# A change to a kernel

A Trainium2 kernel in raw Bass. Each change is traced through the code before it is run; then its result is given, and at the end why.

## The inputs

From the reference program:

~~~python
D_MODEL = 1024
BATCH = 1
SEQ = 512
DEPTH = 1
CTX_LEN = 256
GRID_W = 64
N_MOD = 6
POOL_WINDOWS = (2, 4, 8, 16)
N_POOL_GROUPS = len(POOL_WINDOWS)
POOL_GROUP_DIM = D_MODEL // 8
D_POOL = N_POOL_GROUPS * POOL_GROUP_DIM
HEAD_DIM = 64
N_HEADS = D_MODEL // HEAD_DIM
D_RWKV = N_HEADS * HEAD_DIM
N_DIR = 2
LORA_W = 64
LORA_A = 64
LORA_G = 128
SHORT_CONV = 3
D_CONV = 3 * D_RWKV + N_DIR * LORA_W + N_DIR * LORA_A + LORA_G
N_BRANCHES = 2
D_IN = D_POOL + D_CONV + N_BRANCHES * D_MODEL
GN_EPS = 64e-5
RMS_EPS = 1e-6
DECAY_OFFSET = 0.5
N_GROUPS = 4
EXPERTS_PER_GROUP = 8
N_EXPERTS = N_GROUPS * EXPERTS_PER_GROUP
TOP_K = 2
D_EXPERT = D_MODEL // 4
kernel_name = 'hybrid_pool_rwkv7_hmoe_dit'
_drawn_inputs = setup_inputs
def setup_inputs(seed: int = 0) -> dict:
    key = jax.random.key(seed)
    ks = iter(jax.random.split(key, 40))
    L = DEPTH
    def nrm(shape, scale):
        return jax.random.normal(next(ks), shape, jnp.float32) * scale
    conv_base = jnp.array([0.25, 0.5, 0.25], jnp.float32)[None, :, None]
    return {
        'x': nrm((BATCH, SEQ, D_MODEL), 1.0),
        'c': nrm((BATCH, D_MODEL), 1.0),
        'ctx': nrm((BATCH, CTX_LEN, D_MODEL), 1.0),
        'c_ctx': nrm((D_MODEL,), 1.0),
        'ada_w': nrm((L, D_MODEL, N_MOD * D_MODEL), 0.5 * D_MODEL ** -0.5),
        'ada_b': nrm((L, N_MOD * D_MODEL), 0.02),
        'norm_gains': 1.0 + nrm((L, 4, D_MODEL), 0.05),
        'w_in': nrm((L, D_MODEL, D_IN), D_MODEL ** -0.5),
        'conv_w': conv_base + nrm((L, SHORT_CONV, D_CONV), 0.05),
        'pool_w': nrm((L, N_POOL_GROUPS, POOL_GROUP_DIM, POOL_GROUP_DIM), POOL_GROUP_DIM ** -0.5),
        'pool_scale': 1.0 + nrm((L, D_POOL), 0.05),
        'pool_proj': nrm((L, D_POOL, D_MODEL), D_POOL ** -0.5),
        'w0': jax.random.uniform(next(ks), (L, N_DIR, D_RWKV), jnp.float32, -6.0, 0.0),
        'w2': nrm((L, N_DIR, LORA_W, D_RWKV), 0.1),
        'a0': nrm((L, N_DIR, D_RWKV), 0.5),
        'a2': nrm((L, N_DIR, LORA_A, D_RWKV), 0.1),
        'g2': nrm((L, LORA_G, D_RWKV), LORA_G ** -0.5),
        'k_k': 0.85 + nrm((L, D_RWKV), 0.05),
        'k_a': 1.0 + nrm((L, D_RWKV), 0.05),
        'r_k': nrm((L, N_HEADS, HEAD_DIM), 0.1),
        'lnx_w': 1.0 + nrm((L, D_RWKV), 0.05),
        'lnx_b': nrm((L, D_RWKV), 0.02),
        'rwkv_proj': nrm((L, D_RWKV, D_MODEL), D_RWKV ** -0.5),
        'w_out': nrm((L, D_MODEL, D_MODEL), D_MODEL ** -0.5),
        'router_group_w': nrm((L, D_MODEL, N_GROUPS), D_MODEL ** -0.5),
        'router_group_b': nrm((L, N_GROUPS), 0.01),
        'router_expert_w': nrm((L, D_MODEL, N_EXPERTS), D_MODEL ** -0.5),
        'router_expert_b': nrm((L, N_EXPERTS), 0.01),
        'expert_w_gate': nrm((L, N_EXPERTS, D_MODEL, D_EXPERT), D_MODEL ** -0.5),
        'expert_w_up': nrm((L, N_EXPERTS, D_MODEL, D_EXPERT), D_MODEL ** -0.5),
        'expert_w_down': nrm((L, N_EXPERTS, D_EXPERT, D_MODEL), D_EXPERT ** -0.5),
    }
def setup_inputs(seed=0):
    import zlib
    import numpy as np
    out = dict(_drawn_inputs(seed))
    spreads = {}
    factors = {'lnx_b': 3.52}
    for name, (base, spread) in spreads.items():
        noise = np.random.default_rng([zlib.crc32(name.encode()), seed]).standard_normal(out[name].shape)
        drawn = base * np.exp(spread * noise) if base else spread * noise
        out[name] = __import__('jax').numpy.asarray(drawn.astype(out[name].dtype))
    for name, factor in factors.items():
        out[name] = (out[name] * factor).astype(out[name].dtype)
    return out
~~~

## The kernel

This version passes the check below. Parts that the changes do not touch are left out, as marked.

~~~python
from contextlib import ExitStack
import concourse.bass as bass
import numpy as np
from concourse import mybir
F32 = mybir.dt.float32
U32 = mybir.dt.uint32
I32 = mybir.dt.int32
ALU = mybir.AluOpType
ACT = mybir.ActivationFunctionType
AX = mybir.AxisListType
ds = bass.ds
P = 128
D = 1024
KT = D // P
SEQ, CTX = 512, 256
TOK = CTX + SEQ
HD = 64
C = 64
CTX_CHUNKS, LAT_CHUNKS = CTX // C, SEQ // C
CHUNKS = CTX_CHUNKS + LAT_CHUNKS
# ... lines 21 to 31 left out
MASKS = ["ident", "heads", "eye", "before", "ones", "both", "both_back"]
# ... lines 33 to 36 left out
    same = (r // HD) == (c // HD)
# ... lines 38 to 46 left out
    rows = SEQ // GRID_W
# ... lines 48 to 62 left out
        self.sem, self.names = sem, names
        self.at = {n: k + 1 + len(names) for k, n in enumerate(names)}
# ... lines 65 to 67 left out
    def done(self, name, ins):
        assert self.names[self.next % len(self.names)] == name, (name, self.names[self.next % len(self.names)])
        self.next += 1
        ins.then_inc(self.sem, 1)
# ... lines 72 to 75 left out
    sb = lambda n, s: ctx.enter_context(nc.sbuf_tensor(n, s, F32))
# ... lines 77 to 80 left out
        sb = lambda n, s, d=F32: ctx.enter_context(nc.sbuf_tensor(n, s, d))
        sem = lambda n: ctx.enter_context(nc.semaphore(n))
# ... lines 83 to 86 left out
        lhs = sb("clhs", [P, KT, P])
# ... lines 88 to 90 left out
        first = sb("mod_first", [P, 2 * D])
        acc = sb("mod_acc", [P, NR, 512])
        rest = g["hT"][:, :, :].rearrange("p k t -> p (k t)")[:, 0:NR * 512].rearrange("p (n c) -> p n c", n=NR)
        ps = [ctx.enter_context(nc.psum_tensor(f"mod_ps{k}", [P, 512], F32)) for k in range(4)]
# ... lines 95 to 98 left out
        turned, stored = sem("turned"), sem("mod_stored")
# ... lines 100 to 182 left out
        sb = lambda n, s, d=F32: ctx.enter_context(nc.sbuf_tensor(n, s, d))
        sem = lambda n: ctx.enter_context(nc.semaphore(n))
# ... lines 185 to 189 left out
        root, normed, turned, evac = sem("root"), sem("normed"), sem("x_turned"), sem("x_evac")
# ... lines 191 to 228 left out
        sb = lambda n, s, d=F32: ctx.enter_context(nc.sbuf_tensor(n, s, d))
        sem = lambda n: ctx.enter_context(nc.semaphore(n))
        w = sb("lr_w", [P, 3, KT, P])
        y = sb("lr_y", [P, 3, TOK])
        ps = [[ctx.enter_context(nc.psum_tensor(f"lr_ps{j}{k}", [P, 512], F32)) for k in range(2)] for j in range(3)]
# ... lines 234 to 289 left out
def prepare(nc, g, I):
    with ExitStack() as ctx:
        sb = lambda n, s, d=F32: ctx.enter_context(nc.sbuf_tensor(n, s, d))
        sem = lambda n: ctx.enter_context(nc.semaphore(n))
# ... lines 294 to 303 left out
        kd, bb = sb("pr_kd", [P, 2, TOK]), sb("pr_bb", [P, TOK])
        k_ka, k_rest = sb("pr_kka", [P, TOK]), sb("pr_krest", [P, TOK])
        rkd = sb("pr_rkd", [P, SEQ])
        KR = sb("pr_KR", [P, 2, CHUNKS, 2, C])
        BK = sb("pr_BK", [P, 2, CHUNKS, 2, C])
        one_less = sb("pr_1ka", [P, 1])
        bank = [ctx.enter_context(nc.psum_tensor(f"pr_ps{j}", [P, 512], F32)) for j in range(8)]
# ... lines 311 to 314 left out
        pe_s, act_s, dve_s, pool_s = sem("pr_pe"), sem("pr_act"), sem("pr_dve"), sem("pr_pool")
# ... lines 316 to 320 left out
        dve_o = Order(dve_s, ["conv_k", "kraw", "conv_r", "kds", "conv_v", "cum0", "cum1", "guard", "bonus", "kk", "dec0", "dec1"])
# ... lines 322 to 328 left out
        with nc.Block() as block:
            @block.sync
            def _(sp):
# ... lines 332 to 338 left out
                def store(m, at, at_v):
                    sp.wait_ge(dve_s, dve_o.value("conv_v", m))
                    sp.dma_start(flat(g["v_dram"], at_v, NV).rearrange("(c p t) -> p c t", c=CHUNKS, p=P),
                                 v[:, :].rearrange("p (c t) -> p c t", t=C)).then_inc(vstored, 16)
# ... lines 343 to 348 left out
                with sp.Fori(0, KT // 2 - 1) as i:
                    for u in range(2):
                        m = i * 2 + u
                        at, at_v = sp.snap(i * 2 * NO + u * NO), sp.snap(i * 2 * NV + u * NV)
# ... lines 353 to 366 left out
            def _(pe):
                pe_o.start(pe)
                with pe.Fori(0, KT // 2) as i:
                    for u in range(2):
# ... lines 371 to 381 left out
                        def low(name):
                            maps, src, d, pair = low_rank[name]
# ... lines 384 to 408 left out
            def _(act):
                act_o.start(act)
                with act.Fori(0, KT // 2) as i:
                    for u in range(2):
# ... lines 413 to 415 left out
                        def tap(name, used):
                            _j, y, b, bc, q = mixed[name]
                            act.wait_ge(dve_s, dve_o.value(used, m, 1))
                            if name == "v":
                                act.wait_ge(vstored, (m + 1) * 16)
                            act.wait_ge(pe_s, pe_o.value(name, m))
# ... lines 422 to 425 left out
                        def sig(name):
                            _maps, _src, d, pair = low_rank[name]
                            y, p0 = (rate, P_A0 + d) if name[0] == "a" else (s_dec, P_W0 + d)
                            act.wait_ge(pe_s, pe_o.value(name, m))
# ... lines 430 to 437 left out
                        act.wait_ge(dve_s, dve_o.value("kraw", m))
# ... lines 439 to 442 left out
                        for d in range(2):
                            act.wait_ge(dve_s, dve_o.value(f"cum{d}", m))
                            e_in, e_out, e_prev = e_ins[:, d, :], e_outs[:, d, :], e_prevs[:, d, :]
# ... lines 446 to 448 left out
                            if d == 0:
                                act.wait_ge(dve_s, dve_o.value("guard", m))
# ... lines 451 to 454 left out
            def _(pool):
                pool_o.start(pool)
                with pool.Fori(0, KT // 2) as i:
                    for u in range(2):
                        m = i * 2 + u
                        rate = rates[:, u, :, :]
                        pool.wait_ge(dve_s, dve_o.value("kraw", m))
                        for d in range(2):
                            pool.wait_ge(act_s, act_o.value(f"sig_a{d}", m))
# ... lines 464 to 467 left out
            def _(dve):
# ... lines 469 to 477 left out
                with dve.Fori(0, KT // 2) as i:
                    for u in range(2):
# ... lines 480 to 485 left out
                        for name in ("k", "r", "v"):
# ... lines 487 to 492 left out
                            dve.wait_ge(act_s, act_o.value(f"tap_{name}", m))
                            todo = [(b, CTX, SEQ)] + ([(bc, 0, CTX)] if bc is not None else [])
                            for tap in (0, 2):
                                for s, a, n in todo:
                                    dst = y[:, a + 1:a + n] if tap == 0 else y[:, a:a + n - 1]
                                    src = s[:, 0:n - 1] if tap == 0 else s[:, 1:n]
# ... lines 499 to 508 left out
                        for d in range(2):
                            f = slice(None, None, 1 if d == 0 else -1)
                            rs = reset[:, d, :, :].rearrange("p c t -> p (c t)")
                            dve.wait_ge(act_s, act_o.value(f"sig_w{d}", m))
                            dve.tensor_tensor_scan(cum[:, d, f], rs[:, f], s_dec[:, d, f], 0.0, ALU.mult, ALU.add)
                            dve.drain()
                            dve_o.done(f"cum{d}", dve.tensor_tensor(cumx[:, d, :], cum[:, d, :], s_dec[:, d, :], ALU.subtract))
                        dve.wait_ge(pe_s, pe_o.value("norm", m))
                        for part, (a, n) in enumerate(parts):
                            last = dve.tensor_scalar(norm[:, a:a + n], PAIR[0][part][:, 0:n], 1e-24, None, ALU.max)
                        dve_o.done("guard", last)
                        dve.wait_ge(pe_s, pe_o.value("bonus", m))
                        dve_o.done("bonus", dve.tensor_tensor(g["bonus"][:, ds(mreg, 1), :], B_BONUS[:, :].unsqueeze(1), v[:, lat].unsqueeze(1), ALU.mult))
                        dve.wait_ge(act_s, act_o.value("rnorm", m))
                        dve_o.done("kk", dve.tensor_tensor(kk[:, :], kraw[:, :], norm[:, :], ALU.mult))
                        for d in range(2):
                            chunks = lambda x: x.rearrange("p (c t) -> p c t", t=C)
                            e_in, e_out, e_prev = e_ins[:, d, :], e_outs[:, d, :], e_prevs[:, d, :]
                            dve.drain()
                            dve.scalar_tensor_tensor(out=bb[:, :], in0=kk[:, :], scalar=-1.0, in1=rate[:, d, :], op0=ALU.mult, op1=ALU.mult)
                            dve.wait_ge(act_s, act_o.value(f"exp{d}", m))
                            dve.wait_ge(stored[d], (m + 1) * 32)
                            dve.tensor_tensor(KR[:, d, :, 0, :], chunks(kk[:, :]), chunks(e_prev[:, :]), ALU.mult)
# ... lines 532 to 585 stand in the diff
                NO, NV, NY = P * 2 * C, P * C, P * KT * C
                def load_pairs(dst, src, i, sem_):
                    for d in range(2):
                        c = chunk_of(d, i)
                        sp.dma_start(dst[:, d, :, :, :].rearrange("p i b t -> p i (b t)"),
                                     src[d][:, c * NO:(c + 1) * NO].rearrange("i (p n) -> p i n", p=P)).then_inc(sem_, 16)
                def load_v(i):
                    for d in range(2):
# ... lines 594 to 756 stand in the diff
    return {"w": space[:, 0:KT * 512].rearrange("p (k n) -> p k n", k=KT), "pw": sb("pl_pw", [P, 4, P]), "u": sb("pl_u", [P, SEQ // P, 512]),
            "box": space[:, KT * 512:].rearrange("p (j t n) -> p j t n", j=2, n=SEQ), "w_out": space[:, :].rearrange("p (k n) -> p k n", k=KT),
            "pw_loaded": ctx.enter_context(nc.semaphore("pl_pw_loaded")),
            "loaded": ctx.enter_context(nc.semaphore("pl_loaded")), "boxed": [ctx.enter_context(nc.semaphore(f"pl_box{j}")) for j in range(2)]}
def read_out(nc, g, I, ry, pb):
    with ExitStack() as ctx:
        sb = lambda n, s, d=F32: ctx.enter_context(nc.sbuf_tensor(n, s, d))
# ... lines 764 to 770 stand in the diff
        means = [ctx.enter_context(nc.psum_tensor(f"ro_mean{k}", [P, SEQ], F32)) for k in range(2)]
        varis = [ctx.enter_context(nc.psum_tensor(f"ro_var{k}", [P, SEQ], F32)) for k in range(4)]
        inputs = ctx.enter_context(nc.psum_tensor("ro_pool", [P, 512], F32))
        u_made, u_read = sem("ro_u_made"), sem("ro_u_read")
        loaded, y_loaded = sem("ro_loaded"), [sem(f"ro_y{k}") for k in range(2)]
        mean_s, cen_s, sq_s, var_s, rs_s, yn_s = sem("ro_means"), sem("ro_centred"), sem("ro_squared"), sem("ro_vars"), sem("ro_rstd"), sem("ro_normed")
        gate, gated = sem("ro_gates"), sem("ro_gated")
        chan = g["chan"]
        N = 2 * KT
        with nc.Block() as block:
            @block.sync
            def _(sp):
                sp.dma_start(pb["w"][:, :, :], I["w_pool"]).then_inc(pb["loaded"], 16)
# ... lines 784 to 825 left out
            def _(act):
                def read_input(t):
                    act.wait_ge(u_made, t + 1)
                    act.activation(pb["u"][:, t, :], inputs[:, :], ACT.Copy).then_inc(u_read, 1)
                read_input(0)
                read_input(1)
                for j in range(N + 2):
# ... lines 833 to 837 left out
                    if j >= 2:
                        t = j - 2
                        if t % 2 == 1:
# ... lines 841 to 846 left out
                            two = rs[:, t % 4 - 1:t % 4 + 1, :]
                            act.activation(two, two, ACT.Exp, scale=-0.5).then_inc(rs_s, 2)
# ... lines 849 to 874 left out
def pooling(nc, g, I, py, pb, next_loads):
    NT = SEQ // P
    with ExitStack() as ctx:
        sb = lambda n, s, d=F32: ctx.enter_context(nc.sbuf_tensor(n, s, d))
        sem = lambda n: ctx.enter_context(nc.semaphore(n))
        pw, u, box, boxed = pb["pw"], pb["u"], pb["box"], pb["boxed"]
        diff = sb("pl_diff", [P, 4, SEQ])
        ps = [ctx.enter_context(nc.psum_tensor(f"pl_ps{k}", [P, SEQ], F32)) for k in range(8)]
# ... lines 883 to 915 left out
def merge_buffers(nc, ctx):
    return ctx.enter_context(nc.sbuf_tensor("mg_w", [P, 2, MG, P], F32)), [ctx.enter_context(nc.semaphore(f"mg_loaded{u}")) for u in range(2)]
def merge(nc, g, I, py, ry, merged, w, loaded, next_loads):
    with ExitStack() as ctx:
        sb = lambda n, s, d=F32: ctx.enter_context(nc.sbuf_tensor(n, s, d))
        sem = lambda n: ctx.enter_context(nc.semaphore(n))
        sig = sb("mg_sig", [P, 2, 2, SEQ])
        ps = [[ctx.enter_context(nc.psum_tensor(f"mg_ps{u}{k}", [P, SEQ], F32)) for k in range(4)] for u in range(2)]
        pe_s, act_s, dve_s = sem("mg_pe"), sem("mg_act"), sem("mg_dve")
        pe_o = Order(pe_s, ["gp", "gr", "pp", "rp"])
        act_o = Order(act_s, ["gp", "gr"])
        dve_o = Order(dve_s, ["pp", "rp", "out"])
        hT = g["hT"]
        NW = P * MG * P
        with nc.Block() as block:
            @block.sync
            def _(sp):
                next_loads(sp)
                with sp.Fori(0, KT // 2 - 1) as i:
                    for u in range(2):
                        at = sp.snap(i * 2 * NW + (u + 2) * NW)
# ... lines 937 to 975 left out
        sb = lambda n, s, d=F32: ctx.enter_context(nc.sbuf_tensor(n, s, d))
        sem = lambda n: ctx.enter_context(nc.semaphore(n))
        rows = sb("po_rows", [P, 3, D])
# ... lines 979 to 984 left out
        ps = [ctx.enter_context(nc.psum_tensor(f"po_ps{k}", [P, D], F32)) for k in range(2)]
# ... lines 986 to 1018 left out
                def turn(t):
                    pe.wait_ge(dve_f, t + 1)
                    if t:
                        pe.wait_ge(act_fT, t)
                    for k in range(KT):
                        last = pe.transpose(pt[:, k, :], f[:, t % 2, k * P:k * P + P], g["ident"])
                    last.then_inc(pe_t, 1)
# ... lines 1026 to 1093 left out
        sb = lambda n, s, d=F32: ctx.enter_context(nc.sbuf_tensor(n, s, d))
        sem = lambda n: ctx.enter_context(nc.semaphore(n))
# ... lines 1096 to 1101 left out
        e32, O1, O2, both, pre, tmp = (t32(f"rt_x{j}") for j in range(6))
# ... lines 1103 to 1108 left out
        ps = ctx.enter_context(nc.psum_tensor("rt_ps", [P, NT + 1, NE], F32))
        pt = ctx.enter_context(nc.psum_tensor("rt_pt", [P, TILES], F32))
        ex, ex_done, cst, both_ready, pref = sem("rt_exp_in"), sem("rt_exp"), sem("rt_cst"), sem("rt_both"), sem("rt_prefix")
        slots_ready, scattered, tab, turned = sem("rt_slots"), sem("rt_scattered"), sem("rt_tab"), sem("rt_turned")
        X = AX.X
# ... lines 1114 to 1228 left out
                    dve.tensor_copy(R["slot"][:, j, :], s1[:, :, :].rearrange("p t a -> p (t a)"))
# ... lines 1230 to 1240 left out
        sb = lambda n, s, d=F32: ctx.enter_context(nc.sbuf_tensor(n, s, d))
        sem = lambda n: ctx.enter_context(nc.semaphore(n))
# ... lines 1243 to 1257 left out
        def index(pool, v, tile):
            return pool.tensor_copy(idx[:, v, :], R["tok"][:, ds(tile, 1)])
# ... lines 1260 to 1262 left out
        def turn(pe, v):
            for k in range(KT):
                last = pe.transpose(p_x[:, k, :], xe[:, v, k * P:k * P + P], g["ident"])
            return last
# ... lines 1267 to 1291 left out
        def store(sp, v, at, sem_):
            sp.dma_start(flat(g["y_dram"], at, NYE).rearrange("(p n) -> p n", p=P), y[:, v, :]).then_inc(sem_, 16)
# ... lines 1294 to 1378 left out
                def rows(t, v, round_):
                    act.wait_ge(s["down"], t + 1)
                    act.wait_ge(yst[v], (round_ + 1) * 16)
                    copy_y(act, v).then_inc(s["y"], 1)
# ... lines 1383 to 1435 left out
                pool.sem_inc(s["turned"], 1)
# ... lines 1437 to 1479 left out
        sb = lambda n, s, d=F32: ctx.enter_context(nc.sbuf_tensor(n, s, d))
        sem = lambda n: ctx.enter_context(nc.semaphore(n))
        rows = sb("cb_rows", [P, NT, 2, D])
# ... lines 1483 to 1575 left out
        sb = lambda n, s, d=F32: ctx.enter_context(nc.sbuf_tensor(n, s, d))
        dram = lambda n, s, d=F32: nc.dram_tensor(n, s, d, kind="Internal").ap()
        g = {"masks": sb("masks_sb", [P, NM, P]), "chan": sb("chan_sb", [P, 64]), "mod": sb("mod_cols", [P, 2 * KT, 2])}
# ... lines 1579 to 1589 left out
        g["decay_end"] = sb("decay_end", [P, 2, CHUNKS, KT])
# ... lines 1591 to 1625 left out
        R = {"slot": sb("slot", [P, 2, SEQ // P], U32), "gate": sb("gate", [P, 2, SEQ // P]), "tok": sb("tok", [P, TILES], U32),
             "spill_expert": sb("spill_expert", [P, SPILL], I32), "spill_tiles": sb("spill_tiles", [P, 1], I32)}
# ... lines 1628 to 1643 left out
~~~

## The check

Each version is built for the chip and then run in the instruction-level simulator with its race detector on. The run must end, and the outputs must be finite and agree with the reference within bounds. A version can fail by a data race, a semaphore race, a deadlock, NaN or inf, wrong values, a read of memory that it has not written, or a refusal by the build. The simulator fills memory that was never written with NaN and refuses most reads of bytes that still belong to an earlier tile. The race detector takes semaphore waits and drains, with what follows from them, as order. Queue order serves between TensorE's matmuls and transposes, except in the row-tile case below; on another engine it does not order a compute instruction's write after an earlier compute instruction's read, whatever the distance. It also counts as data races, when nothing orders them, two engines on one PSUM bank and 32-partition quadrant, reads included; two matmuls from different row tiles of one tiling mode into one bank and quadrant; and two Pool instructions in which different Q7 cores both read or both write the same 16 partitions, the cores being counted from each operand's start partition. A wait on an engine's compute instruction covers its earlier compute instructions. Most reads of SBUF or PSUM bytes last written under another tensor's name are refused, padding included.

## Change 1, to the kernel above

~~~diff
--- before.py
+++ after.py
@@ -532,54 +532,74 @@
                             dve.tensor_tensor(KR[:, d, CTX_CHUNKS:, 1, :], chunks(r[:, lat]), chunks(e_in[:, lat]), ALU.mult)
                             dve.tensor_copy(g["decay_end"][:, d, :, ds(mreg, 1)], chunks(e_in[:, :])[:, :, (C - 1) * (1 - d):(C - 1) * (1 - d) + 1])
                             dve.drain()
-                            dve.tensor_tensor(BK[:, d, :, 0, :], chunks(bb[:, :]), chunks(e_out[:, :]), ALU.mult)
-                            dve_o.done(f"dec{d}", dve.tensor_tensor(BK[:, d, :, 1, :], chunks(kd[:, d, :]), chunks(e_out[:, :]), ALU.mult))
-FRONT = ("B", "T1", "Kh", "Tr1", "G2", "Bt", "X2", "Kt", "G4", "Tr2", "Vt", "X4", "G8", "Tr4", "X8", "G16", "Tr8", "X16", "G32", "Tr16", "Z32")
-BACK_AFTER = {"X4": "SX", "Tr4": "U", "X8": "Y", "X16": "S"}
-BY_DVE = ("B", "T1", "Kh", "X2", "X4", "X8", "X16", "Z32", "S")
-def recurrence_stages():
+                            dve.tensor_tensor(BK[:, d, :, 1 - u, :], chunks(bb[:, :]), chunks(e_out[:, :]), ALU.mult)
+                            dve_o.done(f"dec{d}", dve.tensor_tensor(BK[:, d, :, u, :], chunks(kd[:, d, :]), chunks(e_out[:, :]), ALU.mult))
+LEVEL_FILL = {2: "XTr", 4: "U", 8: "Y", 32: "S"}
+def recurrence_units():
     out = []
     for i in range(CHUNKS + 1):
-        for s in FRONT:
-            if i < CHUNKS:
-                out.append((s, i))
-            back = BACK_AFTER.get(s)
-            if back and i and (back != "Y" or i - 1 >= CTX_CHUNKS):
-                out.append((back, i - 1))
+        k = i - 1
+        back = lambda s, d: [(s, k, d)] if k >= 0 and (s != "Y" or k >= CTX_CHUNKS) else []
+        front = lambda s, d: [(s, i, d)] if i < CHUNKS else []
+        for part in range(4):
+            out += front("Z", part)
+        for s in ("Vt", "BKt"):
+            out += front(s, 0) + front(s, 1)
+        out += back("P", 0) + back("P", 1)
+        for b in (2, 4, 8, 16, 32):
+            for s in (f"G{b}", f"Tr{b // 2}"):
+                out += front(s, 0) + front(s, 1)
+            fill = LEVEL_FILL.get(b)
+            for d in range(2):
+                out += back(fill, d) if fill and d == 0 else []
+                out += front(f"X{b}", d)
+            out += back(fill, 1) if fill else []
     return out
 def recurrence(nc, g):
-    H = KT // 2
+    Q = KT // 2
     OWN = (slice(0, HD), slice(HD, P))
-    STAGES = recurrence_stages()
-    halves = lambda names: {(s, i, h): n + 1 for n, (s, i, h) in enumerate((s, i, h) for s, i in names for h in range(2))}
-    pe_at = halves(STAGES)
-    act_at = halves([("M" if s == "B" else s, i) for s, i in STAGES if s == "B" or s not in BY_DVE])
-    dve_at = halves([(s, i) for s, i in STAGES if s in BY_DVE and (s != "B" or i >= CTX_CHUNKS)])
-    position = {x: n for n, x in enumerate(STAGES)}
+    UNITS = recurrence_units()
+    unit_at = {x: n for n, x in enumerate(UNITS)}
+    pe_at = {x: n + 1 for n, x in enumerate(UNITS)}
+    act_at, dve_at = {}, {}
+    by_act, by_dve = [], []
+    for s, i, d in UNITS:
+        if s in ("Vt", "BKt", "XTr", "U") or s[0] == "G" or s[0:2] == "Tr":
+            by_act += [("Vt first", i, d)] if s == "Vt" else []
+            by_act += [(s, i, d)]
+        if s == "P":
+            by_act += [("P state", i, d)] + ([("P out", i, d)] if i >= CTX_CHUNKS else [])
+        if s in ("Z", "U", "Y", "S") or (s[0] == "X" and s != "XTr"):
+            by_dve += [(s, i, d)]
+        if s == "Z" and d % 2 == 1:
+            by_dve += [("T1", i, d // 2)]
+        if s == "X16":
+            by_dve += [("turned", i, d)]
+    act_at = {x: n + 1 for n, x in enumerate(by_act)}
+    dve_at = {x: n + 1 for n, x in enumerate(by_dve)}
     def chunk_of(d, i):
         if d == 0:
             return i
         return CTX_CHUNKS - 1 - i if i < CTX_CHUNKS else CHUNKS - 1 - (i - CTX_CHUNKS)
-    def rows(d, hh, across):
-        return OWN[1 - hh] if across and d == 1 else OWN[hh]
+    def pair_of(q, side):
+        return 2 * q + 1 - side
     with ExitStack() as ctx:
         sem = lambda nm: ctx.enter_context(nc.semaphore(nm))
         sb = lambda nm, s: ctx.enter_context(nc.sbuf_tensor(f"rc_{nm}", [P, 2] + s, F32))
         two = lambda nm, s: [sb(f"{nm}{u}", s) for u in range(2)]
-        KR, Ak = two("KR", [KT, 2, C]), two("Ak", [KT, 2, C])
-        Arb, Bt, Kt, Vt, Tt, yc = (two(nm, [KT, C]) for nm in ("Arb", "Bt", "Kt", "Vt", "Tt", "yc"))
-        BK, V = sb("BK", [KT, 2, C]), sb("V", [KT, C])
-        M, T, G, X, U, S = (sb(nm, [KT, C]) for nm in ("M", "T", "G", "X", "U", "S"))
-        bank = ctx.enter_context(nc.psum_tensor("rc_ps", [P, 2, 2, 2, H, P], F32))
+        KR, Z, UV, BKt, yc = two("KR", [KT, 2, C]), two("Z", [2, KT, 2 * C]), two("UV", [KT, 2, C]), two("BKt", [KT, 2, C]), two("yc", [Q, 2, C])
+        BK, V, S = sb("BK", [KT, 2, C]), sb("V", [KT, C]), sb("S", [KT, C])
+        T, Tf, X = (sb(nm, [Q, 2, C]) for nm in ("T", "Tf", "X"))
+        G = sb("G", [2, Q, C])
+        Tt, XT = (sb(nm, [Q, 2, C]) for nm in ("Tt", "XT"))
+        bank = ctx.enter_context(nc.psum_tensor("rc_ps", [P, 4, 2, 512], F32))
         kr_loaded, bk_loaded, v_loaded = [sem("rc_kr0"), sem("rc_kr1")], sem("rc_bk"), sem("rc_v")
-        pe_s, act_s, dve_s, eye_s = sem("rc_pe"), sem("rc_act"), sem("rc_dve"), sem("rc_eye")
+        pe_s, act_s, dve_s, eye_s, clear_s = sem("rc_pe"), sem("rc_act"), sem("rc_dve"), sem("rc_eye"), sem("rc_clear")
         state_s = sem("rc_state")
         y_stored = [sem("rc_y_stored0"), sem("rc_y_stored1")]
-        half = lambda x, h: x[:, :, H * h:H * h + H, :]
-        flatten = lambda x: x[:, :, :, :].rearrange("p d i c -> p (d i) c")
         eyes = g["mask"]("eye")[:, 0:C].unsqueeze(1).to_broadcast([P, 2 * KT, C])
-        def ps(stage, i, h):
-            return bank[:, position[(stage, i)] % 2, h, :, :, :]
+        def slot(stage, i, d):
+            return bank[:, unit_at[(stage, i, d)] % 4, :, :]
         with nc.Block() as block:
             @block.sync
             def _(sp):
@@ -594,163 +614,238 @@
                         c = chunk_of(d, i)
                         sp.dma_start(V[:, d, :, :], g["v_dram"][:, c * NV:(c + 1) * NV].rearrange("i (p t) -> p i t", p=P)).then_inc(v_loaded, 16)
                 def store(i):
-                    sp.wait_ge(act_s, act_at[("Y", i, 1)])
+                    sp.wait_ge(dve_s, dve_at[("Y", i, 1)])
                     for d in range(2):
                         at = (chunk_of(d, i) - CTX_CHUNKS) * NY
                         sp.dma_start(g["y_chunks"][d:d + 1, at:at + NY].rearrange("a (p n) -> (a p) n", p=P),
-                                     yc[i % 2][:, d, :, :].rearrange("p i t -> p (i t)")).then_inc(y_stored[i % 2], 16)
+                                     yc[i % 2][:, d, :, :, :].rearrange("p q s t -> p (q s t)")).then_inc(y_stored[i % 2], 16)
                 load_pairs(BK, g["bk_dram"], 0, bk_loaded)
                 load_pairs(KR[0], g["kr_dram"], 0, kr_loaded[0])
                 load_v(0)
                 load_pairs(KR[1], g["kr_dram"], 1, kr_loaded[1])
-                for i in range(1, CHUNKS):
-                    sp.wait_ge(pe_s, pe_at[("Kt", i - 1, 1)])
-                    load_pairs(BK, g["bk_dram"], i, bk_loaded)
-                    sp.wait_ge(pe_s, pe_at[("Vt", i - 1, 1)])
-                    load_v(i)
-                    if i >= 2:
-                        sp.wait_ge(pe_s, pe_at[("Y" if i - 2 >= CTX_CHUNKS else "SX", i - 2, 1)])
+                for i in range(1, CHUNKS + 1):
+                    if i < CHUNKS:
+                        sp.wait_ge(pe_s, pe_at[("BKt", i - 1, 1)])
+                        load_pairs(BK, g["bk_dram"], i, bk_loaded)
+                        load_v(i)
+                    if i >= 2 and i < CHUNKS:
+                        sp.wait_ge(pe_s, pe_at[("P", i - 2, 1)])
                         load_pairs(KR[i % 2], g["kr_dram"], i, kr_loaded[i % 2])
                     if i - 2 >= CTX_CHUNKS:
                         store(i - 2)
-                store(CHUNKS - 2)
                 store(CHUNKS - 1)
                 for u in range(2):
                     sp.wait_ge(y_stored[u], LAT_CHUNKS // 2 * 2 * 16)
             @block.tensor
             def _(pe):
-                def wait_evacuated(stage, i, h):
-                    if stage == "B":
-                        pe.wait_ge(act_s, act_at[("M", i, h)])
-                    if (stage, i, h) in dve_at:
-                        pe.wait_ge(dve_s, dve_at[(stage, i, h)])
-                    elif (stage, i, h) in act_at:
-                        pe.wait_ge(act_s, act_at[(stage, i, h)])
-                def products(stage, i, terms, made=(), across=False, wide=C):
-                    for h in range(2):
-                        n = position[(stage, i)]
-                        if n >= 2:
-                            wait_evacuated(*STAGES[n - 2], h)
-                        for m in made:
-                            if m == "M":
-                                pe.wait_ge(act_s, act_at[("M", i, h)])
-                            else:
-                                wait_evacuated(m, i, h)
-                        out = ps(stage, i, h)
-                        for k in range(H):
-                            p = H * h + k
-                            for j, (lhs, rhs, far) in enumerate(terms):
-                                for d in range(2):
-                                    for hh in range(2):
-                                        at = rows(d, hh, far)
-                                        last = pe.matmul(out[rows(d, hh, across), d, k, 0:wide], lhs(at, d, p), rhs(at, d, p), start=(j == 0), stop=(j == len(terms) - 1))
-                        last.then_inc(pe_s, 1)
-                of = lambda x: (lambda at, d, p: x[at, d, p, :])
-                part_of = lambda x, j: (lambda at, d, p: x[at, d, p, j, :])
-                eye = lambda at, d, p: g["ident"][at, at]
-                def back(stage, i):
-                    u = i % 2
-                    if stage == "SX":
-                        if i:
-                            pe.wait_ge(dve_s, dve_at[("S", i - 1, 1)])
-                        else:
-                            pe.wait_ge(state_s, 1)
-                        products("SX", i, [(part_of(KR[u], 0), of(S), False), (part_of(Ak[u], 0), of(Vt[u]), False)], made=("Vt", "Kh"), across=True)
-                    elif stage == "U":
-                        products("U", i, [(of(Tt[u]), of(X), True)], made=("SX", "Z32"))
-                    elif stage == "Y":
-                        products("Y", i, [(of(S), part_of(KR[u], 1), False), (of(Vt[u]), part_of(Ak[u], 1), False), (of(U), of(Arb[u]), False)], made=("U", "B"))
-                    else:
-                        products("S", i, [(of(Bt[u]), of(U), False), (of(Kt[u]), of(Vt[u]), False)], made=("U", "Bt", "Kt"))
+                def wait_read(stage, i, d):
+                    name = ("P out" if i >= CTX_CHUNKS else "P state") if stage == "P" else stage
+                    if (name, i, d) in act_at:
+                        pe.wait_ge(act_s, act_at[(name, i, d)])
+                    if (stage, i, d) in dve_at:
+                        pe.wait_ge(dve_s, dve_at[(stage, i, d)])
+                def begin(stage, i, d):
+                    n = unit_at[(stage, i, d)]
+                    if n >= 4:
+                        wait_read(*UNITS[n - 4])
+                    return slot(stage, i, d)
+                def operands(i, part):
+                    d, u = part // 2, i % 2
+                    w = 2 * C if i >= CTX_CHUNKS else C
+                    out = begin("Z", i, part)
+                    for j in range(Q):
+                        p = part % 2 * Q + j
+                        for b in range(2):
+                            at = OWN[b]
+                            last = pe.matmul(out[:, b, j * P:j * P + w], BK[at, d, p, :, :].rearrange("p j t -> p (j t)"),
+                                             KR[u][at, d, p, :, :].rearrange("p j t -> p (j t)")[:, 0:w], start=True, stop=True)
+                    last.then_inc(pe_s, 1)
+                def turn(stage, i, d, src, n=Q):
+                    out = begin(stage, i, d)
+                    for q in range(n):
+                        last = pe.transpose(out[:, q // Q, q % Q * P:q % Q * P + P], src(q), g["ident"])
+                    last.then_inc(pe_s, 1)
+                def state_products(i, d):
+                    u, w = i % 2, 2 * C if i >= CTX_CHUNKS else C
+                    out = begin("P", i, d)
+                    for q in range(Q):
+                        for s in range(2):
+                            p = pair_of(q, s)
+                            for term in range(2):
+                                for b in range(2):
+                                    to = out[OWN[b], q // 2, (q % 2 * 2 + s) * P:(q % 2 * 2 + s) * P + w]
+                                    if term == 0:
+                                        pe.matmul(to, S[OWN[b], d, p, :], KR[u][OWN[b], d, p, :, :].rearrange("p j t -> p (j t)")[:, 0:w], start=True, stop=False)
+                                    else:
+                                        last = pe.matmul(to, UV[u][:, d, p, b, :], Z[u][:, d, b, p, 0:w], start=False, stop=True)
+                    last.then_inc(pe_s, 1)
+                def across(stage, i, d, lhs, rhs, there):
+                    out = begin(stage, i, d)
+                    for q in range(Q):
+                        for s in range(2):
+                            for b in range(2):
+                                at, to, k = (OWN[s], OWN[b], s) if there else (OWN[b], OWN[s], b)
+                                last = pe.matmul(out[to, k, q * C:q * C + C], lhs(at, q, s, b), rhs(at, q, s, b), start=True, stop=True)
+                    last.then_inc(pe_s, 1)
                 for i in range(CHUNKS + 1):
-                    u = i % 2
-                    if i < CHUNKS:
+                    u, k, v = i % 2, i - 1, (i - 1) % 2
+                    front = i < CHUNKS
+                    if front:
                         pe.wait_ge(bk_loaded, (i + 1) * 32)
                         pe.wait_ge(kr_loaded[u], (i // 2 + 1) * 32)
-                        wide = 2 * C if i >= CTX_CHUNKS else C
-                        kr = lambda at, d, p: KR[u][at, d, p, :, :].rearrange("p b t -> p (b t)")[:, 0:wide]
-                    for stage in FRONT:
-                        if i == CHUNKS:
-                            pass
-                        elif stage == "B":
-                            products("B", i, [(part_of(BK, 0), kr, False)], wide=wide)
-                        elif stage == "T1":
-                            products("T1", i, [(part_of(KR[u], 0), part_of(BK, 0), False)])
-                        elif stage == "Kh":
-                            products("Kh", i, [(part_of(BK, 1), kr, False)], wide=wide)
-                        elif stage == "Bt":
-                            products("Bt", i, [(part_of(BK, 0), eye, False)])
-                        elif stage == "Kt":
-                            products("Kt", i, [(part_of(BK, 1), eye, False)])
-                        elif stage == "Vt":
-                            pe.wait_ge(v_loaded, (i + 1) * 32)
-                            products("Vt", i, [(of(V), eye, False)])
-                        elif stage[0] == "G":
-                            b = int(stage[1:])
-                            products(stage, i, [(of(M), of(T), False)], made=("M", "T1") if b == 2 else (f"X{b // 2}",), across=True)
-                        elif stage[0:2] == "Tr":
-                            b = int(stage[2:])
-                            products(stage, i, [(of(T), eye, False)], made=("T1" if b == 1 else f"X{b}",), across=True)
-                        elif stage[0] == "X":
-                            b = int(stage[1:])
-                            products(stage, i, [(of(Tt[u]), of(G), True)], made=(f"G{b}", f"Tr{b // 2}"))
-                        else:
-                            products("Z32", i, [(of(G), of(Tt[u]), True)], made=("G32", "Tr16"), across=True)
-                        if stage in BACK_AFTER and (BACK_AFTER[stage], i - 1) in position:
-                            back(BACK_AFTER[stage], i - 1)
+                        for part in range(4):
+                            operands(i, part)
+                        pe.wait_ge(v_loaded, (i + 1) * 32)
+                        for d in range(2):
+                            turn("Vt", i, d, lambda q: V[:, d, 2 * q:2 * q + 2, :].rearrange("p a t -> p (a t)"))
+                        for d in range(2):
+                            turn("BKt", i, d, lambda p: BK[:, d, p, :, :].rearrange("p j t -> p (j t)"), KT)
+                    if k >= 0:
+                        pe.wait_ge(clear_s, k + 1)
+                        for d in range(2):
+                            if k:
+                                pe.wait_ge(dve_s, dve_at[("S", k - 1, d)])
+                            else:
+                                pe.wait_ge(state_s, 1)
+                            pe.wait_ge(act_s, act_at[("Vt", k, d)])
+                            state_products(k, d)
+                    def fill(b, d):
+                        if k < 0:
+                            return
+                        if b == 2:
+                            pe.wait_ge(act_s, act_at[("P state", k, d)])
+                            turn("XTr", k, d, lambda q: XT[:, d, q, :, :].rearrange("p s t -> p (s t)"))
+                        elif b == 4:
+                            pe.wait_ge(act_s, act_at[("XTr", k, d)])
+                            out = begin("U", k, d)
+                            pe.wait_ge(dve_s, dve_at[("X32", k, d)])
+                            for q in range(Q):
+                                for h in range(2):
+                                    for s in range(2):
+                                        last = pe.matmul(out[OWN[s], 0, (2 * q + h) * C:(2 * q + h) * C + C], Tf[OWN[s], d, q, h, :], X[OWN[s], d, q, h, :], start=True, stop=True)
+                            last.then_inc(pe_s, 1)
+                        elif b == 8 and k >= CTX_CHUNKS:
+                            pe.wait_ge(act_s, act_at[("U", k, d)])
+                            pe.wait_ge(dve_s, dve_at[("U", k, d)])
+                            across("Y", k, d, lambda at, q, s, h: UV[v][at, d, pair_of(q, s), h, :], lambda at, q, s, h: Z[v][at, d, h, pair_of(q, s), C:P], True)
+                        elif b == 32:
+                            pe.wait_ge(act_s, act_at[("U", k, d)])
+                            pe.wait_ge(dve_s, dve_at[("U", k, d)])
+                            out = begin("S", k, d)
+                            for p in range(KT):
+                                for h in range(2):
+                                    last = pe.matmul(out[OWN[h], 0, p * C:p * C + C], BKt[v][:, d, p, h, :], UV[v][:, d, p, h, :], start=True, stop=True)
+                            last.then_inc(pe_s, 1)
+                    for b in (2, 4, 8, 16, 32):
+                        if front:
+                            for d in range(2):
+                                made = "T1" if b == 2 else f"X{b // 2}"
+                                pe.wait_ge(dve_s, dve_at[(made, i, d)])
+                                across(f"G{b}", i, d, lambda at, q, s, h: Z[u][at, d, h, pair_of(q, s), 0:C], lambda at, q, s, h: T[at, d, q, h, :], True)
+                            for d in range(2):
+                                turn(f"Tr{b // 2}", i, d, lambda q: T[:, d, q, :, :].rearrange("p b t -> p (b t)"))
+                        for d in range(2):
+                            if d == 0:
+                                fill(b, 0)
+                            if front:
+                                pe.wait_ge(act_s, act_at[(f"Tr{b // 2}", i, d)])
+                                of_tt = lambda at, q, s, h: Tt[at, d, q, s, :]
+                                of_g = lambda at, q, s, h: G[at, d, s, q, :]
+                                if b < 32:
+                                    across(f"X{b}", i, d, of_tt, of_g, False)
+                                else:
+                                    across("X32", i, d, of_g, of_tt, False)
+                        fill(b, 1)
             @block.scalar
             def _(act):
-                for stage, i in STAGES:
+                for s, i, d in UNITS:
                     u = i % 2
-                    if stage != "B" and stage in BY_DVE:
-                        continue
-                    dst = {"B": M, "Bt": Bt[u], "Kt": Kt[u], "Vt": Vt[u], "SX": X, "U": U, "Y": yc[u]}.get(stage, G if stage[0] == "G" else Tt[u])
-                    if stage == "Y" and i - 2 >= CTX_CHUNKS:
-                        act.wait_ge(y_stored[u], (i - CTX_CHUNKS) // 2 * 32)
-                    for h in range(2):
-                        act.wait_ge(pe_s, pe_at[(stage, i, h)])
-                        act.activation(half(dst, h), ps(stage, i, h)[:, :, :, 0:C], ACT.Copy).then_inc(act_s, 1)
+                    src = slot(s, i, d)
+                    turned = src[:, 0, :].rearrange("p (q b t) -> p q b t", q=Q, b=2)
+                    if (s, i, d) in act_at or s == "P":
+                        act.wait_ge(pe_s, pe_at[(s, i, d)])
+                    if s == "Vt":
+                        act.activation(UV[u][0:HD, d, 0::2, :, :], turned[0:HD], ACT.Copy).then_inc(act_s, 1)
+                        act.activation(UV[u][HD:P, d, 1::2, :, :], turned[HD:P], ACT.Copy).then_inc(act_s, 1)
+                    elif s == "BKt":
+                        act.activation(BKt[u][:, d, :, :, :].rearrange("p i b t -> p (i b t)"), src.rearrange("p k n -> p (k n)"), ACT.Copy).then_inc(act_s, 1)
+                    elif s == "P":
+                        both = src.rearrange("p k (j n) -> p (k j) n", n=P)
+                        act.activation(XT[:, d, :, :, :].rearrange("p q s t -> p (q s) t"), both[:, :, 0:C], ACT.Copy).then_inc(act_s, 1)
+                        if i >= CTX_CHUNKS:
+                            if i - 2 >= CTX_CHUNKS:
+                                act.wait_ge(y_stored[u], (i - CTX_CHUNKS) // 2 * 32)
+                            act.activation(yc[u][:, d, :, :, :].rearrange("p q s t -> p (q s) t"), both[:, :, C:P], ACT.Copy).then_inc(act_s, 1)
+                    elif s == "XTr":
+                        act.activation(X[:, d, :, :, :], turned, ACT.Copy).then_inc(act_s, 1)
+                    elif s == "U":
+                        act.activation(UV[u][0:HD, d, 1::2, :, :], turned[0:HD], ACT.Copy).then_inc(act_s, 1)
+                    elif s[0] == "G":
+                        act.activation(G[:, d, :, :, :], src[:, :, 0:Q * C].rearrange("p s (q t) -> p s q t", q=Q), ACT.Copy).then_inc(act_s, 1)
+                    elif s[0:2] == "Tr":
+                        act.activation(Tt[:, d, :, :, :], turned, ACT.Copy).then_inc(act_s, 1)
             @block.gpsimd
             def _(pool):
-                pool.tensor_copy(flatten(T), eyes).then_inc(eye_s, 1)
-                for i in range(CHUNKS - 1):
-                    pool.wait_ge(pe_s, pe_at[("Tr16", i, 1)])
-                    pool.tensor_copy(flatten(T), eyes).then_inc(eye_s, 1)
+                pool.tensor_copy(T[:, :, :, :, :].rearrange("p d q b t -> p (d q b) t"), eyes).then_inc(eye_s, 1)
+                for i in range(CHUNKS):
+                    u = i % 2
+                    pool.drain()
+                    if i >= 2:
+                        pool.wait_ge(pe_s, pe_at[("S", i - 2, 1)])
+                    pool.memset(UV[u][0:HD, :, 1::2, :, :].rearrange("p d i b t -> p d i (b t)"), 0.0)
+                    pool.memset(UV[u][HD:P, :, 0::2, :, :].rearrange("p d i b t -> p d i (b t)"), 0.0)
+                    pool.drain().then_inc(clear_s, 1)
+                    if i < CHUNKS - 1:
+                        pool.wait_ge(pe_s, pe_at[("Tr16", i, 1)])
+                        pool.wait_ge(dve_s, dve_at[("turned", i, 1)])
+                        pool.tensor_copy(T[:, :, :, :, :].rearrange("p d q b t -> p (d q b) t"), eyes).then_inc(eye_s, 1)
             @block.vector
             def _(dve):
-                mask = lambda nm, w: g["masks"][:, MASKS.index(nm):MASKS.index(nm) + 2, w].unsqueeze(2)
-                level = lambda b: mask(f"level{b}", slice(0, C)).to_broadcast([P, 2, H, C]).bitcast(U32)
+                mask = lambda nm, d, w: g["masks"][:, MASKS.index(nm) + d, 0:w]
+                level = lambda b, d: mask(f"level{b}", d, C).unsqueeze(1).unsqueeze(1).to_broadcast([P, 2, Q, C]).bitcast(U32)
                 dve.memset(S[:, :, :, :], 0.0)
                 dve.drain().then_inc(state_s, 1)
-                for stage, i in STAGES:
+                for s, i, d in by_dve:
                     u = i % 2
-                    if stage not in BY_DVE:
-                        continue
-                    wide = 2 * C if i >= CTX_CHUNKS else C
-                    for h in range(2):
-                        if stage == "B" and i < CTX_CHUNKS:
-                            continue
-                        dve.wait_ge(pe_s, pe_at[(stage, i, h)])
-                        src = ps(stage, i, h)
-                        if stage == "B":
-                            dve.wait_ge(act_s, act_at[("M", i, h)])
-                            dve.tensor_tensor(half(Arb[u], h), src[:, :, :, C:P], mask("both", slice(C, P)).to_broadcast([P, 2, H, C]), ALU.mult).then_inc(dve_s, 1)
-                        elif stage == "T1":
-                            dve.wait_ge(eye_s, i + 1)
-                            dve.copy_predicated(half(T, h), level(1), src[:, :, :, 0:C]).then_inc(dve_s, 1)
-                        elif stage == "Kh":
-                            dve.tensor_tensor(half(Ak[u][:, :, :, :, :].rearrange("p d i b t -> p d i (b t)"), h)[:, :, :, 0:wide], src[:, :, :, 0:wide], mask("both", slice(0, wide)).to_broadcast([P, 2, H, wide]), ALU.mult).then_inc(dve_s, 1)
-                        elif stage == "Z32":
-                            dve.copy_predicated(half(Tt[u], h), level("32t"), src[:, :, :, 0:C]).then_inc(dve_s, 1)
-                        elif stage[0] == "X":
-                            dve.copy_predicated(half(T, h), level(int(stage[1:])), src[:, :, :, 0:C]).then_inc(dve_s, 1)
-                        else:
-                            dve.tensor_tensor(half(S, h), half(S, h), src[:, :, :, 0:C], ALU.add)
-                            dve.drain()
-                            for d in range(2):
-                                ends = g["decay_end"][:, d, chunk_of(d, i), H * h:H * h + H].unsqueeze(2).to_broadcast([P, H, C])
-                                last = dve.tensor_tensor(S[:, d, H * h:H * h + H, :], S[:, d, H * h:H * h + H, :], ends, ALU.mult)
-                            last.then_inc(dve_s, 1)
+                    if s not in ("T1", "turned"):
+                        dve.wait_ge(pe_s, pe_at[(s, i, d)])
+                        src = slot(s, i, d)
+                        by_side = src[:, :, 0:Q * C].rearrange("p k (q t) -> p k q t", q=Q)
+                    if s == "Z":
+                        w, dd, at = 2 * C if i >= CTX_CHUNKS else C, d // 2, d % 2 * Q
+                        dve.tensor_tensor(Z[u][:, dd, :, at:at + Q, 0:w], src.rearrange("p b (j n) -> p b j n", n=P)[:, :, :, 0:w],
+                                          mask("both", dd, w).unsqueeze(1).unsqueeze(1).to_broadcast([P, 2, Q, w]), ALU.mult).then_inc(dve_s, 1)
+                    elif s == "T1":
+                        dve.drain()
+                        if i and d == 0:
+                            dve.wait_ge(pe_s, pe_at[("X32", i - 1, 1)])
+                        for side in range(2):
+                            at = OWN[side]
+                            dve.transpose(G[at, d, :, :, :], Z[u][at, d, :, 1 - side::2, 0:C])
+                        dve.drain()
+                        dve.wait_ge(eye_s, i + 1)
+                        dve.copy_predicated(T[:, d, :, :, :].rearrange("p q b t -> p b q t"), level(1, d), G[:, d, :, :, :]).then_inc(dve_s, 1)
+                    elif s == "turned":
+                        dve.drain()
+                        dve.transpose(Tf[:, d, :, :, :].rearrange("p q b t -> p (q b t)"), T[:, d, :, :, :].rearrange("p q b t -> p (q b t)")).then_inc(dve_s, 1)
+                    elif s == "X32":
+                        dve.drain()
+                        dve.copy_predicated(Tf[:, d, :, :, :].rearrange("p q b t -> p b q t"), level("32t", d), by_side).then_inc(dve_s, 1)
+                    elif s[0] == "X":
+                        dve.copy_predicated(T[:, d, :, :, :].rearrange("p q b t -> p b q t"), level(int(s[1:]), d), by_side).then_inc(dve_s, 1)
+                    elif s == "U":
+                        turned = src[:, 0, :].rearrange("p (q b t) -> p q b t", q=Q, b=2)
+                        dve.tensor_copy(UV[u][HD:P, d, 0::2, :, :], turned[HD:P]).then_inc(dve_s, 1)
+                    elif s == "Y":
+                        dve.wait_ge(act_s, act_at[("P out", i, d)])
+                        out = yc[u][:, d, :, :, :].rearrange("p q s t -> p s q t")
+                        dve.tensor_tensor(out, out, by_side, ALU.add).then_inc(dve_s, 1)
+                    else:
+                        state = S[:, d, :, :]
+                        ends = g["decay_end"][:, d, chunk_of(d, i), :].unsqueeze(2).to_broadcast([P, KT, C])
+                        dve.tensor_tensor(state, state, src[:, 0, :].rearrange("p (i t) -> p i t", i=KT), ALU.add)
+                        dve.drain()
+                        dve.tensor_tensor(state, state, ends, ALU.mult).then_inc(dve_s, 1)
 def pool_buffers(nc, ctx):
     sb = lambda n, s: ctx.enter_context(nc.sbuf_tensor(n, s, F32))
     space = sb("pl_w_box", [P, KT * D])
@@ -764,7 +859,7 @@
         sem = lambda n: ctx.enter_context(nc.semaphore(n))
         g2, b2 = sb("ro_g2", [P, D]), sb("ro_b2", [P, KT])
         y = sb("ro_y", [P, 2, LAT_CHUNKS, KT, C])
-        tile = lambda d, k: y[:, d, :, k, :]
+        tile = lambda d, k: y[:, d, :, k + 1 - 2 * (k % 2), :]
         by_chunk = lambda x: x.rearrange("p (c t) -> p c t", t=C)
         sq, rs = sb("ro_sq", [P, 2, SEQ]), sb("ro_rs", [P, 4, SEQ])
         gates = ctx.enter_context(nc.psum_tensor("ro_gates", [P, SEQ], F32))
~~~

### Trace

1. Hunks in order.
   - `prepare`: `BK[:, d, :, 1 - u, :]` takes bb and `BK[:, d, :, u, :]` takes kd.
   - Stage list: `recurrence_units` replaces the old one; the units carry a direction.
   - Buffers: Z, UV, BKt, Tf, XT are new; the PSUM is `[P, 4, 2, 512]`, four slots of two banks; `clear_s` is new.
   - All five queues are rewritten.
   - `read_out`: `tile` reads y at `k + 1 - 2 * (k % 2)`.

2. Layout. u is the parity of pair m. An even pair stores (kd, bb), an odd one (bb, kd). `operands` uses all 128 columns of BK as stationary, so Z rows 0-63 are kd for even pairs and bb for odd ones. `turn("Vt")` takes pairs 2q and 2q+1, putting pair 2q at rows 0-63; the copies go to `UV[0:HD, d, 0::2]` and `UV[HD:P, d, 1::2]`, so V faces kd. `pair_of(q, s) = 2q+1-s` gives side 0 the odd pair, whose rows 0-63 are bb. U goes to `[0:HD, 1::2]` and `[HD:P, 0::2]`. The halves agree.

3. Output order. P writes position `q*2+s`, and yc is `[Q, 2, C]`, so position 2q+1 holds pair 2q. `tile(d, 0)` reads 1 and `tile(d, 1)` reads 0. Correct. The y loads are left out; the swap stays within a neighbouring pair.

4. Algebra. Old T1 was a matmul with M's operands exchanged; now 32x32 block transposes of Z give it. Does a block transpose suffice? The Trainium skill's VectorE page says the transpose handles only 32x32 blocks. `level(1, d)` keeps elements inside 2x2 diagonal blocks, so diagonal 32-blocks are enough. `turned` transposes T after X16, when only diagonal 32-blocks are nonzero over the identity; again blockwise equals full. X32 uses G as stationary and Tt as moving, like old Z32, and is merged with `level32t`. G2 now uses masked Z instead of raw M. The triangular blocks kept by the levels lie in the causal part, which "both" keeps, as Ak used it. U = Tf.T X, as before.

5. P and S. P adds S.T KR and UV.T Z over 128 rows. While U is absent its rows must be zero: Pool memsets `[0:HD, 1::2]` and `[HD:P, 0::2]`, then `drain().then_inc(clear_s, 1)`; PE waits `clear_s >= k+1`. S uses BKt (kd and bb turned alike) against V and U together, giving old Bt·U + Kt·V. Y adds only the U half, since P out already holds S and V terms.

6. PSUM row tiles. Z: row half b goes to bank b. `across` with there: rows s, bank s; without: rows b, bank b. U: rows s to partitions `OWN[s]`, different quadrants of one bank. P: term 0 rows b to `OWN[b]`; term 1 uses all 128 rows, another tiling mode. No two row tiles of one mode meet in a bank and quadrant within a unit. Could P's `start=True` erase a partial sum? Per pair both terms finish before the next pair starts; the two b groups use different quadrants. The PSUM page's zero region is bank by quadrant, so no open group is cleared.

7. Slot reuse. `begin` waits on the readers of unit n-4. Vt, BKt, G, Tr and XTr have Scalar entries; Z, X, Y and S have Vector entries; U has both; P uses "P out" for i >= 4, else "P state". Scalar reads U rows 0-63 and Vector 64-127: separate quadrants. PE order for d is fill(0), X0, X1, fill(1), equal to the list; b=16 has no fill; Y starts at k=4 in both.

8. Semaphores by hand. Pool: eye 1; i=0 clear 1, waits Tr16(0,1) and turned(0,1), eye 2; i=1 clear 2, eye 3; i=2 waits S(0,1), which PE issues in trip 1, clear 3. P(0) in trip 1 needs clear 1; T1(2) needs eye 3, due after trip 1; P(2) in trip 3 needs clear 3. No cycle. At i=12 PE runs only P(11) and fills. SP at i=2 waits P(0,1), in PE trip 1, before KR[0] reloads; trip 1 uses KR[1], preloaded. Store(4) at SP i=6 waits Y(4,1) of PE trip 5. Scalar at P(6) waits `y_stored[0] >= 32`, given by store(4). Each parity totals 4*32 = 128, the final wait.

9. Is Z ready for P? PE waits no Z entry there, but G2(k,1) waited on T1(k,1), and Vector order is Z0, Z1, T1(0), Z2, Z3, T1(1). Covered. Z[u] rewriting at i waits PE Z(i), after Y(i-2) and P(i-2).

10. G is written by Vector in T1 and Scalar in G2. T1 waits X32(i-1,1), PE's last reader, itself behind Scalar's Tr16 and so G32. Scalar's G2 waits PE G2, which waited T1 with its `copy_predicated`. T1 drains between Z and the transposes and again before the predicated copy. T: Pool's eye waits Tr16 and turned, the last readers. Tf: turned(i) follows PE X16(i,d), after U(i-1,0) and U(i-1,1) at level 4; drains stand before turned and X32. X and XT are rewritten only after later PE units.

11. UV: Scalar's Vt(i) waits PE Vt(i), after S(i-2). Pool waits S(i-2,1), which waited both U writers. Vector's U write follows P, hence clear. yc: the Vector add waits "P out"; the next Scalar write waits the store. Scalar's BKt(k) precedes its U(k), which S waits for.

12. Pool cores. The memset from partition 64 starts at core 0, while the 128-partition eye copy serves those rows with core 4. Is that a Pool race? Drains stand before both memsets and after them, so the copies are ordered; the two memsets touch disjoint partitions. GpSimd never touches PSUM here.

13. Legality and space. The transpose inputs and outputs start in the same quadrant; the T1 input is strided `[64, 2, 4, 64]`, and the Trainium skill does not say that more than one free dimension is refused. Two SBUF inputs of a Vector instruction all start at partition 0. Buffers grow from 118784 to 131072 bytes per partition, 12 KiB; the full total cannot be formed. Context Z columns 64-127 are never read, since w = 64 there and Y starts later.

14. Weighing. No race, cycle or wrong index was found. The riskiest access is T1's transpose into G, closed by `dve.wait_ge(pe_s, pe_at[("X32", i - 1, 1)])` and its drains. Remaining risk is space, the transpose's operand shape and the hidden y loads. The forecast is a pass.

Verdict before the run: it passes the check (chance of passing: 80 in 100).

### Result

The version passed the check. It also gave the right result on a Trainium2 chip.

## Why change 1 passed

A near version failed with a data race:

~~~text
RaceCondition: Serialization hazard (Pool instruction with Q7 core 4 writing SBUF partitions 64-79 then Pool instruction with Q7 core 0 writing SBUF partitions 64-79): the earlier instruction is Pool instruction #42 and engine Pool is only synchronized with Pool instructions through #41 when the current instruction issues; two Q7 cores both reading, or both writing, the same 16 SBUF partitions at the same time can corrupt data and hang the Pool engine (seen on trn2 hardware). Make the Pool engine wait for the earlier instruction's completion before it issues the current one.
Earlier instruction:
[cut]
~~~

From that version to this one:

~~~diff
--- before.py
+++ after.py
@@ -790,4 +790,5 @@
                 for i in range(CHUNKS):
                     u = i % 2
+                    pool.drain()
                     if i >= 2:
                         pool.wait_ge(pe_s, pe_at[("S", i - 2, 1)])
~~~

The easiest place to break was the Pool queue. The eye copy into `T` spans 128 partitions from 0, so core 4 writes partitions 64-79. The added `pool.memset(UV[u][HD:P, :, 0::2, :, :]...` starts at partition 64, so core 0 writes the same partitions. The buffers differ; the conflict is over cores and partitions, and queue order does not serve.

The near version lacks only the `pool.drain()` at the top of the loop. Its message names that pattern: core 4 writing, then core 0, with Pool synchronized through #41 but not #42. The pair is likely the eye copy and the second memset, already in the first trip, where no wait stands between them. Later, `("S", i - 2, 1)` does not help either: PE issues that unit a trip before T1(i), which is what waits for the latest eye copy.

The opposite direction is held by `pool.drain().then_inc(clear_s, 1)`, which the near version also has. The two memsets cover disjoint partitions. The rule is from the check and the message; the message reports the hazard on trn2 hardware.

The kernel before the change had only eye copies in this queue, all from one start. Elsewhere the G rewrite holds through the wait on `("X32", i - 1, 1)` and T1's drains.

The trace in hindsight. The forecast was right. Step 12 decided it: it names core 4 against core 0 and closes the pair with the drains on both sides of the memsets, which the near version's run confirms for the first drain. No step of it fails. Recounted: 118784 and 131072 bytes, `y_stored` 32 at P(6) and 128 at the end, eye 3 for T1(2), clear 3 for P(2).

Step 14 ranked T1's transpose as riskiest; the near run points to the Pool drain instead. Step 4 rests on level masks whose definition is left out, step 3 on unseen y loads, and step 13 could form no full total. The pass settles those three doubts and the strided transpose operand; the right result on the chip supports the values there too.

To carry over. When a change adds Pool instructions on operands starting at another partition, count the Q7 cores from each operand's start and look for a drain or completion wait between neighbours that both write the same 16 partitions, even in different buffers.
